# A change to a kernel

A Trainium2 kernel in Tile for eight cores. Each change is traced through the code before it is run; then its result is given, and at the end why.

## The inputs

From the reference program:

~~~python
D_MODEL = 1024
BATCH = 1
SEQ = 256
DEPTH = 2
GRID_W = 64
NA_HEADS = 8
NA_HEAD_DIM = 64
NA_WIDTH = NA_HEADS * NA_HEAD_DIM
NA_KH_MAX = 8
NA_KW = 16
FN_GROUPS = 8
FN_GROUP_DIM = 64
FN_WIDTH = FN_GROUPS * FN_GROUP_DIM
LRU_BLOCKS = 8
LRU_BLOCK_DIM = 64
LRU_WIDTH = LRU_BLOCKS * LRU_BLOCK_DIM
LRU_C = 8.0
CONV_W = 4
CONV_PAD_LEFT = 2
N_BRANCH = 3
BRANCH_WIDTH = 512
SPLITS = [NA_WIDTH, 2 * NA_WIDTH, 3 * NA_WIDTH, 3 * NA_WIDTH + FN_WIDTH,
          3 * NA_WIDTH + FN_WIDTH + LRU_WIDTH, 3 * NA_WIDTH + FN_WIDTH + 2 * LRU_WIDTH]
IN_COLS = 3 * NA_WIDTH + FN_WIDTH + 2 * LRU_WIDTH + N_BRANCH * D_MODEL
D_FF = 3 * D_MODEL
N_EXPERTS = 8
TOP_K = 2
D_FF_EXPERT = D_FF // TOP_K
N_DENSE = (DEPTH + 1) // 2
N_MOE = DEPTH // 2
RMS_EPS = 1e-6
kernel_name = 'hybrid_na_fnet_rglru_moe_encoder'
_drawn_inputs = setup_float32
def setup_float32(seed: int = 0) -> dict:
    key = jax.random.key(0)
    ks = jax.random.split(key, 24)
    f32 = jnp.float32
    def nrm(kk, shape, scale):
        return jax.random.normal(kk, shape, f32) * scale
    a_c = jax.random.uniform(ks[11], (DEPTH, 2, LRU_WIDTH), f32, 0.9, 0.999)
    a_base = a_c ** (1.0 / LRU_C)
    lru_lambda = jnp.log(a_base) - jnp.log1p(-a_base)
    return {
        'x': nrm(ks[0], (BATCH, SEQ, D_MODEL), 1.0),
        'norm_mix_g': 1.0 + nrm(ks[1], (DEPTH, D_MODEL), 0.02),
        'w_in': nrm(ks[2], (DEPTH, D_MODEL, IN_COLS), D_MODEL ** -0.5),
        'b_in': nrm(ks[3], (DEPTH, IN_COLS), 0.02),
        'na_rpb': nrm(ks[4], (DEPTH, NA_HEADS, 2 * NA_KH_MAX - 1, 2 * NA_KW - 1), 0.02),
        'conv_w': nrm(ks[5], (DEPTH, CONV_W, LRU_WIDTH), CONV_W ** -0.5),
        'conv_b': nrm(ks[6], (DEPTH, LRU_WIDTH), 0.02),
        'lru_wa': nrm(ks[7], (DEPTH, 2, LRU_BLOCKS, LRU_BLOCK_DIM, LRU_BLOCK_DIM), LRU_BLOCK_DIM ** -0.5),
        'lru_ba': nrm(ks[8], (DEPTH, 2, LRU_WIDTH), 0.02),
        'lru_wx': nrm(ks[9], (DEPTH, 2, LRU_BLOCKS, LRU_BLOCK_DIM, LRU_BLOCK_DIM), LRU_BLOCK_DIM ** -0.5),
        'lru_bx': nrm(ks[10], (DEPTH, 2, LRU_WIDTH), 0.02),
        'lru_lambda': lru_lambda,
        'w_branch': nrm(ks[12], (DEPTH, N_BRANCH, BRANCH_WIDTH, D_MODEL), BRANCH_WIDTH ** -0.5),
        'w_out': nrm(ks[13], (DEPTH, D_MODEL, D_MODEL), D_MODEL ** -0.5),
        'norm_ffn_g': 1.0 + nrm(ks[14], (DEPTH, D_MODEL), 0.02),
        'ffn_w_gu': nrm(ks[15], (N_DENSE, D_MODEL, 2 * D_FF), D_MODEL ** -0.5),
        'ffn_w_down': nrm(ks[16], (N_DENSE, D_FF, D_MODEL), D_FF ** -0.5),
        'router_w': nrm(ks[17], (N_MOE, D_MODEL, N_EXPERTS), D_MODEL ** -0.5),
        'moe_w_gu': nrm(ks[18], (N_MOE, N_EXPERTS, D_MODEL, 2 * D_FF_EXPERT), D_MODEL ** -0.5),
        'moe_w_down': nrm(ks[19], (N_MOE, N_EXPERTS, D_FF_EXPERT, D_MODEL), D_FF_EXPERT ** -0.5),
        'final_g': 1.0 + nrm(ks[20], (D_MODEL,), 0.02),
    }
def setup_float32(seed=0):
    import zlib
    import numpy as np
    out = dict(_drawn_inputs(seed))
    spreads = {}
    factors = {'na_rpb': 14.599, 'lru_ba': 26.001, 'lru_bx': 7.631, 'final_g': 8.692}
    for name, (base, spread) in spreads.items():
        noise = np.random.default_rng([zlib.crc32(name.encode()), seed]).standard_normal(out[name].shape)
        drawn = base * np.exp(spread * noise) if base else spread * noise
        out[name] = __import__('jax').numpy.asarray(drawn.astype(out[name].dtype))
    for name, factor in factors.items():
        out[name] = (out[name] * factor).astype(out[name].dtype)
    return out
def setup_inputs():
    return {k: jnp.asarray(v).astype(jnp.bfloat16) for k, v in setup_float32(0).items()}
~~~

## The kernel

This version passes the check below. Parts that the changes do not touch are left out, as marked.

~~~python
import contextlib
import numpy as np
import concourse.bass as bass
from concourse import mybir
BF = mybir.dt.bfloat16
F16 = mybir.dt.float16
F32 = mybir.dt.float32
ALU = mybir.AluOpType
AF = mybir.ActivationFunctionType
RG = [list(range(8))]
ALL = ("core_a", "core_b", "hbm")
CAP = 96
def input_shard_spec():
    return {
        "na_rpb": (None, ALL, None, None),
        "conv_w": (None, None, ALL),
        "conv_b": (None, ALL),
        "lru_wa": (None, None, ALL, None, None),
        "lru_wx": (None, None, ALL, None, None),
        "lru_ba": (None, None, ALL),
        "lru_bx": (None, None, ALL),
        "lru_lambda": (None, None, ALL),
# ... lines 23 to 45 left out
def kernel(tc, ins, outs):
    nc = tc.nc
    out = outs[0]
    T = _tables()
    dr = {k: nc.inline_tensor(v, name="tbl_" + k) for k, v in T.items()}
    pid = nc.partition_id()
    with contextlib.ExitStack() as es:
# ... lines 53 to 55 left out
        pp = es.enter_context(tc.psum_pool(name="pp", bufs=7))
        pw = es.enter_context(tc.psum_pool(name="pw", bufs=1))
        def W(shape, dt, name, tag=None):
            return wp.tile(shape, dt, name=name, tag=tag or name)
        def S(shape, dt, name, bufs=1, tag=None):
            return ap.tile(shape, dt, name=name, tag=tag or name, bufs=bufs)
        def PS(shape=(128, 512), dt=F32):
            return pp.tile(list(shape), dt, name="bank", tag="bank")
        es.enter_context(tc.manual_schedule(engines={mybir.EngineType.PE, mybir.EngineType.Pool}))
        sy, sc, ve, po, pe = nc.sync, nc.scalar, nc.vector, nc.gpsimd, nc.tensor
        def after(dma, inst):
            tc.add_manual_dep(dma.ins, inst.ins.name,
                              mybir.DependencyInfo(mybir.DependencyClass.Sync, mybir.DependencyReason.DATA))
# ... lines 69 to 71 left out
        ident = W([128, 128], F16, "ident")
        def where(out_, in_, pattern, base, mult, op, fill=0.0):
            po.affine_select(out=out_, in_=in_, pattern=pattern, compare_op=op, fill=fill, base=base, channel_multiplier=mult)
        where(identb[:], one16[:], [[-1, 128]], 0, 1, ALU.is_equal)
        where(ident[:], one16[:], [[-1, 128]], 0, 1, ALU.is_equal)
        xt = S([128, 2, 1024], BF, "xt", tag="rcv")
        for h in range(2):
            sy.dma_start(out=xt[:, h], in_=ins["x"][0, h * 128:h * 128 + 128, :])
        gn = W([128, 2, 8], BF, "gn")
        sc.dma_start(out=gn[:], in_=ins["norm_mix_g"].rearrange("l (p s) -> p l s", s=8))
        wa = [W([128, 8, 7, 64], BF, f"wa{l}") for l in range(2)]
        wg = [W([128, 8, 3, 128], BF, f"wg{l}") for l in range(2)]
        wb, wo = {}, {}
        SEG = {"q": 0, "k": 1, "v": 2, "uf": 3, "ux": 4, "ug": 5}
        PLACE = [("ux", 0), ("q", 2), ("uf", 3), ("k", 4), ("ug", 5), ("v", 6)]
        win = [ins["w_in"][l].rearrange("(p s) c -> p s c", s=8) for l in range(2)]
        def load_wa(l, nm):
            pl = dict(PLACE)[nm]
            return sy.dma_start(out=wa[l][:, :, pl, :], in_=win[l][:, :, bass.ds(pid * 64 + SEG[nm] * 512, 64)])
        def load_wg(l, k):
            return sy.dma_start(out=wg[l][:, :, k, :], in_=win[l][:, :, bass.ds(pid * 128 + 3072 + k * 1024, 128)])
        def load_wb(l):
            wb[l] = W([128, 3, 4, 128], BF, f"wb{l}", tag="wb")
            return sy.dma_start(out=wb[l][:], in_=ins["w_branch"][l].rearrange("k (p s) c -> p k s c", s=4))
# ... lines 96 to 99 left out
        cb = W([128, 2], BF, "cb")
        lrp = W([128, 3, 2], BF, "lrp")
        def load_lrp(j, nm):
            po.dma_start(out=lrp[:, j, :], in_=ins[nm].rearrange("l a d -> (a d) l"))
        load_lrp(0, "lru_lambda")
        for h in range(2):
            po.dma_start(out=cw[h * 64:h * 64 + 64], in_=ins["conv_w"].rearrange("l t d -> d l t"))
        braw = W([128, 2, 2, 64], BF, "braw")
        for j, nm in enumerate(("lru_wa", "lru_wx")):
            po.dma_start(out=braw[:, j], in_=ins[nm].rearrange("l a o c d -> (a o c) l d"))
        for j, nm in ((1, "lru_ba"), (2, "lru_bx")):
            load_lrp(j, nm)
        brow = W([1, 2, 6, 64], BF, "brow")
        load_wa(0, "ux")
        sy.dma_start(out=brow[:, 0], in_=ins["b_in"][0:1, 0:3072].rearrange("o (g r) -> o g r", g=6)[:, :, bass.ds(pid * 64, 64)])
        for nm in ("q", "uf", "k"):
            load_wa(0, nm)
        for h in range(2):
# ... lines 118 to 121 left out
        def load_rb(l):
            return sy.dma_start(out=rb[:, l], in_=bass.AP(rpt, l * 465 + 4 * 31 - 48, [[1, 64], [31, 7], [1, 64]]))
# ... lines 124 to 126 left out
        sy.dma_start(out=dft[:], in_=dr["dft"][:, :])
# ... lines 128 to 133 left out
        for j, nm in enumerate(("norm_ffn_g", "norm_mix_g")):
# ... lines 135 to 156 left out
        fg = W([128, 128], BF, "fg")
# ... lines 158 to 178 left out
        late += [lambda: sy.dma_start(out=fg[:], in_=ins["final_g"][bass.ds(pid * 128, 128)].rearrange("(o c) -> o c", o=1).to_broadcast([128, 128]))]
        def release(n, inst):
            for _ in range(n):
                if late:
                    after(late.pop(0)(), inst)
        ones = W([128, 128], BF, "ones")
        ve.memset(ones[:], 1.0)
        ones32 = W([128, 128], F32, "ones32")
        ve.memset(ones32[:], 1.0)
        row1 = W([128, 256], F16, "row1")
        ve.memset(row1[:], 1.0)
        half = W([128, 2], F32, "half")
        ve.memset(half[:], -0.5)
        gnf = W([128, 8], F32, "gnf")
        ve.tensor_copy(gnf[:], gn[:, 0, :])
        uxp = S([128, 259], F16, "uxp")
        ve.memset(uxp[:], 0.0)
        uxb = W([128, 2, 259], F16, "uxb")
        ve.memset(uxb[:], 0.0)
        bd = W([128, 2, 2, 128], BF, "bd")
        ve.memset(bd[:], 0.0)
        def behind(second, first):
            tc.add_manual_dep(second.ins, first.ins.name,
                              mybir.DependencyInfo(mybir.DependencyClass.NoSync, mybir.DependencyReason.DATA))
        turn = [0]
        st = {}
        def entry(*dsts):
            turn[0] += 1
            cm = tc.collective(replica_groups=RG, shared_outs=list(dsts), sems=len(dsts), stream=("even", "odd")[turn[0] % 2])
            return cm, cm.__enter__()
        def bcast(*jobs, entered=None):
            cm, cc = entered or entry(*[j[0] for j in jobs])
            incs = []
            for i, (dst, src, pattern, sizes, form) in enumerate(jobs):
                incs.append(cc.remote_dma_broadcast_einops(dst, src, remote_sem=cc.sems[i], sizes=sizes, **{form: pattern}))
            for i, j in enumerate(jobs):
                cc.wait_inc(cc.sems[i], incs[i], acquire=[j[0]])
            cm.__exit__(None, None, None)
        def r_cols(ssum):
            ms = S([128, 2], F32, "ms")
            ims = ve.tensor_scalar(ms[:], ssum, 1.0 / 1024, 1e-6, ALU.mult, ALU.add)
            rc = S([128, 2], F32, "rc")
            po.tensor_tensor(rc[:], ms[:], half[:], ALU.pow)
            return ms, rc, ims
        def r_diag(ms, rc, want_rms):
            dr_ = S([128, 2, 128], F32, "dr")
            for h in range(2):
                st["dr"] = ve.tensor_scalar(dr_[:, h, :], ident[:], rc[:, h:h + 1], None, ALU.mult)
            if not want_rms:
                return dr_, None
            rm_ = S([128, 2], F32, "rmsc")
            ve.tensor_tensor(rm_[:], ms[:], rc[:], ALU.mult)
            dm = S([128, 2, 128], F16, "dm")
            for h in range(2):
                ve.tensor_scalar(dm[:, h, :], ident[:], rm_[:, h:h + 1], None, ALU.mult)
            return dr_, dm
        def r_spread(dr_):
            pr = PS()
            pe.matmul(pr[:, 0:256], ones32[:], dr_[:].rearrange("p a b -> p (a b)"), start=True, stop=True)
            r = S([128, 256], F32, "r")
            sc.activation(r[:], pr[:, 0:256], AF.Copy)
            return pr, r
        def residual(pds, hown, gcol, n, mm, meanwhile=None):
            hn = S([128, 256], F32, "hown", bufs=2)
            sso = S([128, 2], F32, "sso")
            xg = S([128, 2, 8, 128], F16, "xg", bufs=2)
            pss = PS()
            jobs = []
            sqs = []
            for t in range(2):
                mm(t)
                tok = slice(t * 128, t * 128 + 128)
                ve.scalar_tensor_tensor(hn[:, tok], pds[t][:, 0:128], 0.5, hown[:, tok], ALU.mult, ALU.add)
                x16 = S([128, 128], F16, f"x16{t}", bufs=2)
                ve.tensor_scalar(x16[:], hn[:, tok], gcol, None, ALU.mult)
                sq = S([128, 128], BF, f"sqo{t}")
                sc.activation(sq[:], hn[:, tok], AF.Square)
                sqs.append(sq)
                jobs.append((xg[:, t], x16[:], "R (d s) f -> S (R d) s f", {"s": 8}, "repeat"))
            fill(x16[:], 2, 128)
            for t in range(2):
                pe.matmul(pss[:, t:t + 1], sqs[t][:], ones[:, 0:1], start=True, stop=True)
            release(n, ve.tensor_copy(sso[:], pss[:, 0:2]))
            ssa = S([128, 8, 2], F32, "ssa")
            jobs.append((ssa[:], sso[:], "R p f -> S p R f", None, "repeat"))
            bcast(*jobs)
            if meanwhile is not None:
                meanwhile()
                fill(x16[:], 6, 128)
            else:
                fill(x16[:], 12, 128)
            ssum = S([128, 2], F32, "ssum")
            ve.tensor_reduce(ssum[:], ssa[:].rearrange("p r h -> p h r"), axis=mybir.AxisListType.X, op=ALU.add)
            return xg, ssum, hn
        scrap = pw.tile([128, 512], F32, name="scrap")
        def fill(src, n, w=256):
            for _ in range(n):
                pe.matmul(scrap[:, 0:w], ident[0:src.shape[0], :], src, start=True, stop=True)
        def mixer(l, xg, rcs, st, gcol, n0, n1, n2, n3, hook):
            w = wa[l]
            ms, rc, _ = rcs
            def half(ps, c0, t, stop=False):
                for s in range(8):
                    lh = w[:, s, c0:c0 + 2, :].rearrange("p a b -> p (a b)")
                    i_ = pe.matmul(ps[:, t * 128:t * 128 + 128], lh, xg[:, t, s, :], start=(t == 0 and s == 0), stop=(stop and t == 1 and s == 7))
                return i_
            def whole(ps, c0, stop=False):
                for s in range(8):
                    lh = w[:, s, c0:c0 + 2, :].rearrange("p a b -> p (a b)")
                    i_ = pe.matmul(ps[:, 0:256], lh, xg[:, :, s, :], start=(s == 0), stop=(stop and s == 7))
                return i_
            def close(ps, c0):
                lh = brep[:, l, c0:c0 + 2, :].rearrange("p a b -> p (a b)")
                for h in range(2):
                    pe.matmul(ps[:, h * 128:h * 128 + 128], lh, dm[:, h, :], start=False, stop=(h == 1))
            def value(h):
                for s in range(8):
                    pe.matmul(pv[:, h, 0:64], xg[:, h, s, :], w[:, s, 6, :], start=(s == 0), stop=(s == 7))
            p3 = PS()
            pc = PS()
            release(n0, whole(p3, 0, True) if l == 0 else half(p3, 0, 0))
            def conv(src, first):
                for t in range(4):
                    pe.matmul(pc[:, 0:256], dg[:, l, t, :], src[:, t:t + 256], start=(first and t == 0), stop=(not first and t == 3))
            if l == 0:
                drd, dm = rr0
                prep_cols(0)
                pr, r = r_spread(drd)
                hook(0)
                ve.tensor_tensor(uxp[0:64, 2:258], p3[0:64, 0:256], r[0:64], ALU.mult)
                ve.tensor_tensor(uxp[64:128, 256:0:-1], p3[64:128, 0:256], r[64:128], ALU.mult)
                p1 = PS()
                whole(p1, 2)
                close(p1, 2)
                conv(uxb[:, 0], True)
                p2 = PS()
                whole(p2, 4)
                close(p2, 4)
                hook(1)
                conv(uxp, False)
                pv = PS((128, 2, 256))
                value(0)
                value(1)
            else:
                p1 = PS()
                half(p1, 2, 0)
                pv = PS((128, 2, 256))
                value(0)
                half(p3, 0, 1, True)
                p3s = S([128, 256], F32, "p3s")
                sc.activation(p3s[:], p3[:, 0:256], AF.Copy)
                conv(uxb[:, 1], True)
                drd, dm = r_diag(ms, rc, True)
                pr, r = r_spread(drd)
                half(p1, 2, 1)
                close(p1, 2)
                p2 = PS()
                whole(p2, 4)
                close(p2, 4)
                ve.tensor_tensor(uxp[0:64, 2:258], p3s[0:64], pr[0:64, 0:256], ALU.mult)
                ve.tensor_tensor(uxp[64:128, 256:0:-1], p3s[64:128], pr[64:128, 0:256], ALU.mult)
                conv(uxp, False)
                value(1)
            vt = S([128, 2, 64], F16, "vt")
            for h in range(2):
                sc.activation(vt[:, h, :], pv[:, h, 0:64], AF.Copy, scale=rc[:, h:h + 1])
            qf = S([128, 256], F16, "qf")
            iqf = ve.tensor_tensor(qf[:], p1[:, 0:256], r[:], ALU.mult)
            if l == 0:
                behind(ve.tensor_copy(cbf[:], cb[:]), iqf)
            c = S([128, 256], F16, "c")
            ve.tensor_scalar(c[:], pc[:, 0:256], cbf[:, l:l + 1], None, ALU.add)
            kg = S([128, 256], F16, "kg")
            ve.tensor_tensor(kg[:], p2[:, 0:256], r[:], ALU.mult)
            prr = PS((128, 2, 256))
            for j in range(2):
                pe.matmul(prr[:, j, :], bd[:, j, l, :], c[:], start=True, stop=True)
            yAB = S([128, 4, 2, 256], F16, "yAB")
            yC = S([128, 4, 256], F16, "yC")
# ... lines 358 to 368 left out
            tg = S([128, 256], F32, "tg")
            sc.activation(tg[64:128], u2[64:128], AF.Tanh, scale=0.7978845608028654)
            pS = PS((128, 2, 256))
            for qt in range(2):
                pe.matmul(pS[:, qt, :], qf[0:64, qt * 128:qt * 128 + 128], kg[0:64, :], start=True, stop=True)
            sm = S([128, 2, 256], F32, "sm")
            mx = S([128, 2], F32, "mx")
            for qt in range(2):
                j = 2 - 2 * qt
                ve.tensor_tensor_reduce(sm[:, qt, :], pS[:, qt, :], bias8[:, l, j:j + 4, :].rearrange("p a b -> p (a b)"), 1.0, -3e38, ALU.add, ALU.max, mx[:, qt:qt + 1])
            nm = S([128, 2], F32, "nm")
            pr_ = S([128, 2, 256], F16, "pr_")
# ... lines 381 to 425 left out
            mul = S([128, 256], F32, "mul")
            imul = sc.activation(mul[:], om[:], AF.Sqrt, scale=0.25)
            iy = sc.activation(yab[:, 1, :], pB[0:64, 0:256], AF.Copy)
            behind(iy, imul)
            iy2 = sc.activation(yab[:, 0, :], py[0:64, 0:256], AF.Identity, bias=bv[:, l:l + 1])
            behind(iy2, iy)
            gl = S([128, 256], F32, "gl")
            behind(ve.scalar_tensor_tensor(gl[64:128], tg[64:128], 1.0, u, ALU.add, ALU.mult), ip)
            bt = S([128, 256], F32, "bt")
            ve.tensor_tensor(bt[:], mul[:], ic[:], ALU.mult)
# ... lines 436 to 450 left out
            for k in range(3):
                behind(sc.activation(gt[:, k, :], gs[:, k, :], AF.Tanh, scale=0.5, bias=bgh[:, l, k:k + 1]), iy2)
            fill(hs[:], 6)
            pk = [PS((128, 4, 128)) for t in range(2)]
            pk2 = PS((128, 4, 128))
            mall = S([128, 2, 8, 128], F16, "mall")
            m = S([128, 2, 3, 128], F16, "m")
            def branch(t, k):
                for s in range(4):
                    rhs = yC[:, s, t * 128:t * 128 + 128] if k == 2 else yAB[:, s, k, t * 128:t * 128 + 128]
                    dst = pk2[:, t, :] if k == 2 else pk[t][:, k, :]
                    pe.matmul(dst, wb[l][:, k, s, :], rhs, start=(s == 0), stop=(s == 3))
            for t in range(2):
                tok = slice(t * 128, t * 128 + 128)
                branch(t, 0)
                branch(t, 1)
                ve.scalar_tensor_tensor(m[:, t, 0:2], gt[:, 0:2, tok], 1.0, pk[t][:, 0:2, :], ALU.add, ALU.mult)
                im = ve.tensor_tensor(m[:, t, 0, :], m[:, t, 0, :], m[:, t, 1, :], ALU.add)
            jobs = []
            for t in range(2):
                tok = slice(t * 128, t * 128 + 128)
                branch(t, 2)
                behind(ve.scalar_tensor_tensor(m[:, t, 2], gt[:, 2, tok], 1.0, pk2[:, t, :], ALU.add, ALU.mult), im)
                im = ve.tensor_tensor(m[:, t, 0, :], m[:, t, 0, :], m[:, t, 2, :], ALU.add)
                jobs.append((mall[:, t], m[:, t, 0, :], "R (d s) f -> S (R d) s f", {"s": 8}, "repeat"))
            release(n2, im)
            bcast(*jobs)
            fill(m[:, 0, 0, :], 20, 128)
            pds = [PS() for t in range(2)]
            def mm(t):
                for s in range(8):
                    pe.matmul(pds[t][:, 0:128], wo[l][:, s, :], mall[:, t, s, :], start=(s == 0), stop=(s == 7))
            return residual(pds, st["hown"], gcol(), n3, mm)
        ssum = S([128, 2], F32, "ssum")
        sqj = S([128, 1024], BF, "sqj", tag="part")
        for h in range(2):
            isq = sc.activation(sqj[:], xt[:, h, :], AF.Square, accum_out=ssum[:, h:h + 1])
        rcs0 = r_cols(ssum[:])
        xg = S([128, 2, 8, 128], F16, "xg", bufs=2)
        def spin(n):
            for _ in range(n):
                pe.matmul(scrap[:, 0:128], ones[:], ones[:], start=True, stop=True)
        spin(24)
        SB = ((0, 1, 2), (3, 4, 5), (6, 7))
        pxs = [PS((128, 4, 2, 128), BF) for _ in SB]
        for h in range(2):
            for px, ss_ in zip(pxs, SB):
                for k, s in enumerate(ss_):
                    pe.transpose(px[:, k, h, :], xt[:, h, s:1024:8], identb[:])
        spin(12)
        for b, (px, ss_) in enumerate(zip(pxs, SB)):
            for k, s in enumerate(ss_):
                if b == 2:
                    behind(sc.activation(xg[:, :, s, :], px[:, k], AF.Copy, scale=gnf[:, s:s + 1]), isq)
                else:
                    ie = ve.tensor_scalar(xg[:, :, s, :], px[:, k], gnf[:, s:s + 1], None, ALU.mult)
                    if b:
                        behind(ie, rcs0[2])
        lf = W([128, 2], F32, "lf")
        neg = W([128, 2], F32, "neg")
        ab = W([128, 2], F32, "ab")
# ... lines 512 to 514 left out
        def softplus_head():
            ve.tensor_copy(lf[:], lrp[:, 0, :])
            ve.tensor_scalar(neg[:], lf[:], -1.0, None, ALU.mult)
            ve.tensor_tensor(ab[:], lf[:], neg[:], ALU.min)
            ve.tensor_scalar(sp4[:], neg[:], 0.0, 4.0, ALU.max, ALU.mult)
            ew = W([128, 2], F32, "ew")
            sc.activation(ew[:], ab[:], AF.Exp)
            den = W([128, 2], F32, "den")
            ve.tensor_scalar(den[:], ew[:], 2.0, None, ALU.add)
            return ew, den
        def softplus_tail(ew, den):
            ve.reciprocal(den[:], den[:])
            ve.tensor_tensor(sv[:], ew[:], den[:], ALU.mult)
            s2 = W([128, 2], F32, "s2")
            ve.tensor_tensor(s2[:], sv[:], sv[:], ALU.mult)
            poly = W([128, 2], F32, "poly")
            ve.tensor_scalar(poly[:], s2[:], 1.0 / 15, None, ALU.mult)
            for cc in (13, 11, 9, 7, 5, 3):
                ve.scalar_tensor_tensor(poly[:], poly[:], 1.0 / cc, s2[:], ALU.add, ALU.mult)
            ve.scalar_tensor_tensor(poly[:], poly[:], 1.0, sv[:], ALU.add, ALU.mult)
            ve.scalar_tensor_tensor(sp4[:], poly[:], 8.0, sp4[:], ALU.mult, ALU.add)
            ve.tensor_scalar(nsp4[:], sp4[:], -1.0, None, ALU.mult)
        softplus_tail(*softplus_head())
        rr0 = r_diag(rcs0[0], rcs0[1], True)
        cwf = W([128, 2, 4], F16, "cwf")
        po.tensor_copy(cwf[0:64], cw[0:64])
        po.tensor_copy(cwf[64:128], cw[64:128, :, ::-1])
        dg = W([128, 2, 4, 128], F16, "dg")
        def make_dg(l):
            return ve.tensor_tensor(dg[:, l], ident[:].rearrange("p (o c) -> p o c", o=1).to_broadcast([128, 4, 128]),
                                    cwf[:, l, :].rearrange("p (t o) -> p t o", o=1).to_broadcast([128, 4, 128]), ALU.mult)
        ve.tensor_copy(wa[0][:, :, 1, :], wa[0][:, :, 0, :])
        behind(make_dg(0), st["dr"])
        for a in range(2):
            po.tensor_copy(bd[a * 64:a * 64 + 64, :, :, a * 64:a * 64 + 64], braw[a * 64:a * 64 + 64])
        cbf = W([128, 2], F32, "cbf")
        lbh = W([128, 3, 2], F32, "lbh")
        po.tensor_scalar(lbh[:], lrp[:], 0.5, None, ALU.mult)
        bgh = W([128, 2, 3], F32, "bgh")
        brep = W([128, 2, 7, 64], BF, "brep")
        bias8 = W([128, 2, 6, 64], F32, "bias8")
        bv = W([64, 2], F32, "bv")
        def prep_cols(l):
            pbx = PS()
            for h in range(2):
                pe.matmul(pbx[h * 64:h * 64 + 64, 0:1], brow[0:1, l, SEG["ux"], :], ones[0:1, 0:1], start=True, stop=True)
            pe.matmul(pbx[0:64, 1:2], brow[0:1, l, SEG["v"], :], ones[0:1, 0:1], start=True, stop=True)
            bux = S([128, 1], F32, "bux")
            behind(ve.tensor_copy(bux[:], pbx[:, 0:1]), st["dr"])
            ve.tensor_copy(bv[:, l:l + 1], pbx[0:64, 1:2])
            for lo, hi, o in ((0, 64, 2), (64, 128, 1)):
                ve.tensor_scalar(uxb[lo:hi, l, o:o + 256], row1[lo:hi], bux[lo:hi], None, ALU.mult)
        def prep_bias(l):
            pb = PS()
            for nm, pl in PLACE + [("ux", 1)]:
                pe.matmul(pb[:, pl * 64:pl * 64 + 64], ones[0:1, :], brow[0:1, l, SEG[nm], :], start=True, stop=True)
            sc.activation(brep[:, l].rearrange("p a b -> p (a b)"), pb[:, 0:448], AF.Copy)
        def prep_rpb(l):
            prb = PS((128, 8, 64))
            for h in range(2):
                pe.matmul(prb[h * 64:h * 64 + 64, 0:6, :].rearrange("p a b -> p (a b)"), flip[:], rb[:, l, 1 - h:7 - h, :].rearrange("p a b -> p (a b)"), start=True, stop=True)
            ve.scalar_tensor_tensor(bias8[:, l], prb[:, 0:6, :], 8.0, msk[:].rearrange("p (o c) -> p o c", o=1).to_broadcast([128, 6, 64]), ALU.mult, ALU.add)
        gow = W([128, 2, 2], F32, "gow")
        def hook0(i):
            if i == 0:
                prep_bias(0)
                where(flip[:], one16[0:64, 0:64], [[1, 64]], -63, 1, ALU.is_equal)
                po.tensor_scalar(ii[:].rearrange("p a b -> p (a b)"), ident[:], 0.5, None, ALU.mult)
                po.memset(msk[:], 0.0)
                for h in range(2):
                    ph = slice(h * 64, h * 64 + 64)
                    where(msk[ph, 0:48], msk[ph, 0:48], [[1, 48]], 8, -1, ALU.is_ge, -1e30)
                    where(msk[ph, 16:64], msk[ph, 16:64], [[-1, 48]], -8, 1, ALU.is_gt, -1e30)
                po.tensor_scalar(ncds[:], cds[:], -1.0, None, ALU.mult)
            elif i == 1:
                prep_rpb(0)
            else:
                hown = S([128, 256], F32, "hown", bufs=2)
                px = PS((128, 4, 256), BF)
                for h in range(2):
                    pe.transpose(px[:, 0, h * 128:h * 128 + 128], xt[:, h, bass.ds(pid * 128, 128)], identb[:])
                behind(ve.tensor_copy(hown[:], px[:, 0, :]), st["yc"])
                po.tensor_copy(gow[:], gor[:])
                po.tensor_scalar(bgh[:], bgr[:], 0.5, None, ALU.mult)
                st["hown"] = hown
        xg, ssum, hown = mixer(0, xg, rcs0, st, lambda: gow[:, 0, 0:1], 2, 2, 1, 9, hook0)
        ms, rc, _ = r_cols(ssum[:])
        acts = []
        jobs = []
        for i in range(3):
            pgu = PS((128, 2, 256))
# ... lines 606 to 632 left out
        pds = [PS() for t in range(2)]
        for i in range(2):
            for t in range(2):
                for s in range(8):
                    pe.matmul(pds[t][:, 0:128], fdn[:, s, i, :], acts[i][:, s, t * 128:t * 128 + 128], start=(i == 0 and s == 0), stop=False)
        def mm(t):
            for s in range(8):
                pe.matmul(pds[t][:, 0:128], fdn[:, s, 2, :], acts[2][:, s, t * 128:t * 128 + 128], start=False, stop=(s == 7))
        def next_layer():
            prep_cols(1)
            prep_bias(1)
            prep_rpb(1)
            behind(make_dg(1), im)
            behind(ve.tensor_copy(wa[1][:, :, 1, :], wa[1][:, :, 0, :]), im)
        xg, ssum, hown = residual(pds, hown, gow[:, 1, 1:2], 14, mm, next_layer)
        st["hown"] = hown
        xg, ssum, hown = mixer(1, xg, r_cols(ssum[:]), st, lambda: gow[:, 0, 1:2], 0, 3, 2, 2, lambda i: None)
        ms, rc, ims = r_cols(ssum[:])
        pl = PS((128, 2, 256))
        for h in range(2):
            for s in range(8):
# ... lines 654 to 666 left out
        lo = S([128, 2, 8], F32, "lo")
# ... lines 668 to 686 left out
        def combine():
# ... lines 688 to 693 left out
            ve.tensor_tensor(d[:], d[:], mk[:], ALU.mult)
        def gather(c0):
            pg = S([128, 2, CAP], F16, "pg")
            for h in range(2):
# ... lines 698 to 712 left out
            return xsel
        def scatter_matrix(c0, tag="pct"):
            pcw = S([128, 2, CAP], F16, "pcw")
            ppc = PS((128, 1024), F16)
# ... lines 717 to 736 left out
        def expert_down(ae, pct, put):
            pys = [PS() for _ in range(4)]
            for e, span in [(0, range(6)), (1, range(6))] + [(e, (i,)) for i in range(6, 12) for e in range(2)]:
                for i in span:
                    for q in range(2):
                        o = e * 512 + q * 256
                        pe.matmul(pys[2 * e + q][0:CAP, 0:256], ae[:, i, :], mdn[i][:, o:o + 256], start=(i == 0), stop=(i == 11))
            for e in range(2):
                ye = S([128, 512], F16, "ye", bufs=2)
                sc.activation(ye[0:CAP, 0:256], pys[2 * e][0:CAP, 0:256], AF.Copy)
                ve.tensor_copy(ye[0:CAP, 256:512], pys[2 * e + 1][0:CAP, 0:256])
                for h in range(2):
                    pq = PS()
                    pe.matmul(pq[:], pct[0:CAP, h * 128:h * 128 + 128], ye[0:CAP, :], start=True, stop=True)
                    put(e, h, pq)
        xsel = gather(0)
        combine()
        h16 = S([128, 256], F16, "h16")
# ... lines 755 to 758 left out
        rcm = S([128, 8, 256], F16, "rcm", tag="rcv")
        def cols(t):
            return t[:].rearrange("p (a b) -> p a b", b=128)
        def put_copy(e, h, pq):
            if h:
                sc.activation(parts[:, 4 * e:4 * e + 4, h, :], cols(pq), AF.Copy)
            else:
                ve.tensor_copy(parts[:, 4 * e:4 * e + 4, h, :], cols(pq))
        pz = PS()
        ET = mybir.EngineType
        n_own = nc.values_load(cnt[0:1, 0:1], engines=[ET.PE, ET.Activation, ET.DVE, ET.Pool, ET.SP], min_val=0, max_val=256)
        def put_add(e, h, pq):
            ve.tensor_tensor(parts[:, 4 * e:4 * e + 4, h, :], cols(pq), parts[:, 4 * e:4 * e + 4, h, :], ALU.add)
# ... lines 772 to 778 left out
        with arm.Else():
            expert_down(ae, pct, put_copy)
        bcast((rcm[:], parts[:].rearrange("p s h d -> p s (h d)"), "R p S f -> S p R f", None, "rearrange"))
        for h in range(2):
            pe.matmul(pz[:, h * 128:h * 128 + 128], h16[:, h * 128:h * 128 + 128], ident[:], start=(h == 0), stop=False)
        for q in range(8):
            pe.matmul(pz[:, 0:256], ident[:], rcm[:, q, :], start=False, stop=(q == 7))
        zs = S([128, 2], F32, "zs")
        zz = S([128, 2, 128], F32, "zz")
        zf = S([128, 2, 128], F16, "zf")
        sc.activation(zz[:, 0, :], pz[:, 0:128], AF.Square, accum_out=zs[:, 0:1])
        for h in range(2):
            ve.tensor_tensor(zf[:, h, :], pz[:, h * 128:h * 128 + 128], fg[:], ALU.mult)
        sc.activation(zz[:, 1, :], pz[:, 128:256], AF.Square, accum_out=zs[:, 1:2])
        zall = S([128, 2, 8, 128], F16, "zall", tag="mall")
        zsa = S([128, 8, 2], F32, "zsa")
        ov = out[0].rearrange("(h p) f -> h p f", h=2)
# ... lines 796 to 812 left out
~~~

## The check

Each version is built for the chip and then run in the instruction-level simulator with its race detector on. The run must end, and the outputs must be finite and agree with the reference within bounds. A version can fail by a data race, a semaphore race, a deadlock, NaN or inf, wrong values, a read of memory that it has not written, or a refusal by the build. The simulator fills memory that was never written with NaN and refuses most reads of bytes that still belong to an earlier tile. Tile gives a tile its slot at its first write; tiles of one tag take their slots in the order in which the code first writes them, while other ready work may be reordered; a deadlock over slots is found when the kernel is built. The race detector takes semaphore waits and drains, with what follows from them, as order. Queue order serves between TensorE's matmuls and transposes, except in the row-tile case below; on another engine it does not order a compute instruction's write after an earlier compute instruction's read, whatever the distance. It also counts as data races, when nothing orders them, two engines on one PSUM bank and 32-partition quadrant, reads included; two matmuls from different row tiles of one tiling mode into one bank and quadrant; and two Pool instructions in which different Q7 cores both read or both write the same 16 partitions, the cores being counted from each operand's start partition. A wait on an engine's compute instruction covers its earlier compute instructions. Most reads of SBUF or PSUM bytes last written under another tensor's name are refused, padding included.

## Change 1, to the kernel above

~~~diff
--- before.py
+++ after.py
@@ -78,7 +78,7 @@
         for h in range(2):
             sy.dma_start(out=xt[:, h], in_=ins["x"][0, h * 128:h * 128 + 128, :])
         gn = W([128, 2, 8], BF, "gn")
-        sc.dma_start(out=gn[:], in_=ins["norm_mix_g"].rearrange("l (p s) -> p l s", s=8))
+        sy.dma_start(out=gn[:], in_=ins["norm_mix_g"].rearrange("l (p s) -> p l s", s=8))
         wa = [W([128, 8, 7, 64], BF, f"wa{l}") for l in range(2)]
         wg = [W([128, 8, 3, 128], BF, f"wg{l}") for l in range(2)]
         wb, wo = {}, {}
@@ -107,8 +107,6 @@
         braw = W([128, 2, 2, 64], BF, "braw")
         for j, nm in enumerate(("lru_wa", "lru_wx")):
             po.dma_start(out=braw[:, j], in_=ins[nm].rearrange("l a o c d -> (a o c) l d"))
-        for j, nm in ((1, "lru_ba"), (2, "lru_bx")):
-            load_lrp(j, nm)
         brow = W([1, 2, 6, 64], BF, "brow")
         load_wa(0, "ux")
         sy.dma_start(out=brow[:, 0], in_=ins["b_in"][0:1, 0:3072].rearrange("o (g r) -> o g r", g=6)[:, :, bass.ds(pid * 64, 64)])
@@ -185,16 +183,12 @@
         ve.memset(ones[:], 1.0)
         ones32 = W([128, 128], F32, "ones32")
         ve.memset(ones32[:], 1.0)
-        row1 = W([128, 256], F16, "row1")
-        ve.memset(row1[:], 1.0)
         half = W([128, 2], F32, "half")
         ve.memset(half[:], -0.5)
         gnf = W([128, 8], F32, "gnf")
         ve.tensor_copy(gnf[:], gn[:, 0, :])
         uxp = S([128, 259], F16, "uxp")
         ve.memset(uxp[:], 0.0)
-        uxb = W([128, 2, 259], F16, "uxb")
-        ve.memset(uxb[:], 0.0)
         bd = W([128, 2, 2, 128], BF, "bd")
         ve.memset(bd[:], 0.0)
         def behind(second, first):
@@ -214,9 +208,7 @@
             for i, j in enumerate(jobs):
                 cc.wait_inc(cc.sems[i], incs[i], acquire=[j[0]])
             cm.__exit__(None, None, None)
-        def r_cols(ssum):
-            ms = S([128, 2], F32, "ms")
-            ims = ve.tensor_scalar(ms[:], ssum, 1.0 / 1024, 1e-6, ALU.mult, ALU.add)
+        def r_pow(ms, ims):
             rc = S([128, 2], F32, "rc")
             po.tensor_tensor(rc[:], ms[:], half[:], ALU.pow)
             return ms, rc, ims
@@ -258,7 +250,7 @@
             fill(x16[:], 2, 128)
             for t in range(2):
                 pe.matmul(pss[:, t:t + 1], sqs[t][:], ones[:, 0:1], start=True, stop=True)
-            release(n, ve.tensor_copy(sso[:], pss[:, 0:2]))
+            release(n, ve.tensor_scalar(sso[:], pss[:, 0:2], 1.0 / 1024, 1e-6 / 8, ALU.mult, ALU.add))
             ssa = S([128, 8, 2], F32, "ssa")
             jobs.append((ssa[:], sso[:], "R p f -> S p R f", None, "repeat"))
             bcast(*jobs)
@@ -267,9 +259,9 @@
                 fill(x16[:], 6, 128)
             else:
                 fill(x16[:], 12, 128)
-            ssum = S([128, 2], F32, "ssum")
-            ve.tensor_reduce(ssum[:], ssa[:].rearrange("p r h -> p h r"), axis=mybir.AxisListType.X, op=ALU.add)
-            return xg, ssum, hn
+            ms = S([128, 2], F32, "ms")
+            ims = ve.tensor_reduce(ms[:], ssa[:].rearrange("p r h -> p h r"), axis=mybir.AxisListType.X, op=ALU.add)
+            return xg, r_pow(ms, ims), hn
         scrap = pw.tile([128, 512], F32, name="scrap")
         def fill(src, n, w=256):
             for _ in range(n):
@@ -277,15 +269,15 @@
         def mixer(l, xg, rcs, st, gcol, n0, n1, n2, n3, hook):
             w = wa[l]
             ms, rc, _ = rcs
-            def half(ps, c0, t, stop=False):
+            def half(ps, c0, t):
                 for s in range(8):
                     lh = w[:, s, c0:c0 + 2, :].rearrange("p a b -> p (a b)")
-                    i_ = pe.matmul(ps[:, t * 128:t * 128 + 128], lh, xg[:, t, s, :], start=(t == 0 and s == 0), stop=(stop and t == 1 and s == 7))
+                    i_ = pe.matmul(ps[:, t * 128:t * 128 + 128], lh, xg[:, t, s, :], start=(t == 0 and s == 0), stop=False)
                 return i_
-            def whole(ps, c0, stop=False):
+            def whole(ps, c0):
                 for s in range(8):
                     lh = w[:, s, c0:c0 + 2, :].rearrange("p a b -> p (a b)")
-                    i_ = pe.matmul(ps[:, 0:256], lh, xg[:, :, s, :], start=(s == 0), stop=(stop and s == 7))
+                    i_ = pe.matmul(ps[:, 0:256], lh, xg[:, :, s, :], start=(s == 0), stop=False)
                 return i_
             def close(ps, c0):
                 lh = brep[:, l, c0:c0 + 2, :].rearrange("p a b -> p (a b)")
@@ -293,61 +285,54 @@
                     pe.matmul(ps[:, h * 128:h * 128 + 128], lh, dm[:, h, :], start=False, stop=(h == 1))
             def value(h):
                 for s in range(8):
-                    pe.matmul(pv[:, h, 0:64], xg[:, h, s, :], w[:, s, 6, :], start=(s == 0), stop=(s == 7))
+                    pe.matmul(pv[:, h, 0:64], xg[:, h, s, :], w[:, s, 6, :], start=(h == 0 and s == 0), stop=False)
+            def close_value():
+                for h in range(2):
+                    pe.matmul(pv[:, h, 0:64], dm[:, h, :], brep[:, l, 6, :], start=False, stop=(h == 1))
+            def conv():
+                pc = PS()
+                for h, sl, fl in ((0, slice(2, 258), slice(0, 64)), (1, slice(256, 0, -1), slice(64, 128))):
+                    ve.tensor_tensor(uxp[fl, sl], p3[fl, 0:256], r[fl], ALU.mult)
+                for t in range(4):
+                    pe.matmul(pc[:, 0:256], dg[:, l, t, :], uxp[:, t:t + 256], start=(t == 0), stop=(t == 3))
+                return pc
             p3 = PS()
-            pc = PS()
-            release(n0, whole(p3, 0, True) if l == 0 else half(p3, 0, 0))
-            def conv(src, first):
-                for t in range(4):
-                    pe.matmul(pc[:, 0:256], dg[:, l, t, :], src[:, t:t + 256], start=(first and t == 0), stop=(not first and t == 3))
+            p1 = PS()
+            p2 = PS()
+            pv = PS((128, 2, 256))
             if l == 0:
                 drd, dm = rr0
-                prep_cols(0)
+                release(n0, whole(p3, 0))
+                prep_bias(0)
                 pr, r = r_spread(drd)
+                close(p3, 0)
                 hook(0)
-                ve.tensor_tensor(uxp[0:64, 2:258], p3[0:64, 0:256], r[0:64], ALU.mult)
-                ve.tensor_tensor(uxp[64:128, 256:0:-1], p3[64:128, 0:256], r[64:128], ALU.mult)
-                p1 = PS()
                 whole(p1, 2)
                 close(p1, 2)
-                conv(uxb[:, 0], True)
-                p2 = PS()
+                pc = conv()
+                hook(1)
                 whole(p2, 4)
                 close(p2, 4)
-                hook(1)
-                conv(uxp, False)
-                pv = PS((128, 2, 256))
-                value(0)
-                value(1)
             else:
-                p1 = PS()
-                half(p1, 2, 0)
-                pv = PS((128, 2, 256))
-                value(0)
-                half(p3, 0, 1, True)
-                p3s = S([128, 256], F32, "p3s")
-                sc.activation(p3s[:], p3[:, 0:256], AF.Copy)
-                conv(uxb[:, 1], True)
+                for t in range(2):
+                    i_ = half(p3, 0, t)
+                    half(p1, 2, t)
+                    half(p2, 4, t)
+                    if t == 0:
+                        release(n0, i_)
+                        value(0)
                 drd, dm = r_diag(ms, rc, True)
                 pr, r = r_spread(drd)
-                half(p1, 2, 1)
+                close(p3, 0)
                 close(p1, 2)
-                p2 = PS()
-                whole(p2, 4)
                 close(p2, 4)
-                ve.tensor_tensor(uxp[0:64, 2:258], p3s[0:64], pr[0:64, 0:256], ALU.mult)
-                ve.tensor_tensor(uxp[64:128, 256:0:-1], p3s[64:128], pr[64:128, 0:256], ALU.mult)
-                conv(uxp, False)
                 value(1)
-            vt = S([128, 2, 64], F16, "vt")
-            for h in range(2):
-                sc.activation(vt[:, h, :], pv[:, h, 0:64], AF.Copy, scale=rc[:, h:h + 1])
-            qf = S([128, 256], F16, "qf")
-            iqf = ve.tensor_tensor(qf[:], p1[:, 0:256], r[:], ALU.mult)
-            if l == 0:
-                behind(ve.tensor_copy(cbf[:], cb[:]), iqf)
+                close_value()
+                pc = conv()
             c = S([128, 256], F16, "c")
             ve.tensor_scalar(c[:], pc[:, 0:256], cbf[:, l:l + 1], None, ALU.add)
+            qf = S([128, 256], F16, "qf")
+            ve.tensor_tensor(qf[:], p1[:, 0:256], r[:], ALU.mult)
             kg = S([128, 256], F16, "kg")
             ve.tensor_tensor(kg[:], p2[:, 0:256], r[:], ALU.mult)
             prr = PS((128, 2, 256))
@@ -371,6 +356,13 @@
             pS = PS((128, 2, 256))
             for qt in range(2):
                 pe.matmul(pS[:, qt, :], qf[0:64, qt * 128:qt * 128 + 128], kg[0:64, :], start=True, stop=True)
+            if l == 0:
+                value(0)
+                value(1)
+                close_value()
+            vt = S([128, 2, 64], F16, "vt")
+            for h in range(2):
+                sc.activation(vt[:, h, :], pv[:, h, 0:64], AF.Copy, scale=rc[:, h:h + 1])
             sm = S([128, 2, 256], F32, "sm")
             mx = S([128, 2], F32, "mx")
             for qt in range(2):
@@ -427,7 +419,7 @@
             imul = sc.activation(mul[:], om[:], AF.Sqrt, scale=0.25)
             iy = sc.activation(yab[:, 1, :], pB[0:64, 0:256], AF.Copy)
             behind(iy, imul)
-            iy2 = sc.activation(yab[:, 0, :], py[0:64, 0:256], AF.Identity, bias=bv[:, l:l + 1])
+            iy2 = sc.activation(yab[:, 0, :], py[0:64, 0:256], AF.Copy)
             behind(iy2, iy)
             gl = S([128, 256], F32, "gl")
             behind(ve.scalar_tensor_tensor(gl[64:128], tg[64:128], 1.0, u, ALU.add, ALU.mult), ip)
@@ -452,27 +444,32 @@
                 behind(sc.activation(gt[:, k, :], gs[:, k, :], AF.Tanh, scale=0.5, bias=bgh[:, l, k:k + 1]), iy2)
             fill(hs[:], 6)
             pk = [PS((128, 4, 128)) for t in range(2)]
-            pk2 = PS((128, 4, 128))
+            pk2 = [PS() for t in range(2)]
             mall = S([128, 2, 8, 128], F16, "mall")
             m = S([128, 2, 3, 128], F16, "m")
+            toks = [slice(t * 128, t * 128 + 128) for t in range(2)]
             def branch(t, k):
                 for s in range(4):
-                    rhs = yC[:, s, t * 128:t * 128 + 128] if k == 2 else yAB[:, s, k, t * 128:t * 128 + 128]
-                    dst = pk2[:, t, :] if k == 2 else pk[t][:, k, :]
+                    rhs = yC[:, s, toks[t]] if k == 2 else yAB[:, s, k, toks[t]]
+                    dst = pk2[t][:, 0:128] if k == 2 else pk[t][:, k, :]
                     pe.matmul(dst, wb[l][:, k, s, :], rhs, start=(s == 0), stop=(s == 3))
             for t in range(2):
-                tok = slice(t * 128, t * 128 + 128)
                 branch(t, 0)
                 branch(t, 1)
-                ve.scalar_tensor_tensor(m[:, t, 0:2], gt[:, 0:2, tok], 1.0, pk[t][:, 0:2, :], ALU.add, ALU.mult)
-                im = ve.tensor_tensor(m[:, t, 0, :], m[:, t, 0, :], m[:, t, 1, :], ALU.add)
-            jobs = []
-            for t in range(2):
-                tok = slice(t * 128, t * 128 + 128)
-                branch(t, 2)
-                behind(ve.scalar_tensor_tensor(m[:, t, 2], gt[:, 2, tok], 1.0, pk2[:, t, :], ALU.add, ALU.mult), im)
-                im = ve.tensor_tensor(m[:, t, 0, :], m[:, t, 0, :], m[:, t, 2, :], ALU.add)
-                jobs.append((mall[:, t], m[:, t, 0, :], "R (d s) f -> S (R d) s f", {"s": 8}, "repeat"))
+            branch(0, 2)
+            branch(1, 2)
+            def gated(t):
+                return ve.scalar_tensor_tensor(m[:, t, 0:2], gt[:, 0:2, toks[t]], 1.0, pk[t][:, 0:2, :], ALU.add, ALU.mult)
+            def gated2(t):
+                return ve.scalar_tensor_tensor(m[:, t, 2], gt[:, 2, toks[t]], 1.0, pk2[t][:, 0:128], ALU.add, ALU.mult)
+            def add(t, k):
+                return ve.tensor_tensor(m[:, t, 0, :], m[:, t, 0, :], m[:, t, k, :], ALU.add)
+            im = gated(0)
+            for step in (lambda: gated(1), lambda: add(0, 1), lambda: gated2(0), lambda: add(1, 1), lambda: add(0, 2), lambda: gated2(1), lambda: add(1, 2)):
+                nxt = step()
+                behind(nxt, im)
+                im = nxt
+            jobs = [(mall[:, t], m[:, t, 0, :], "R (d s) f -> S (R d) s f", {"s": 8}, "repeat") for t in range(2)]
             release(n2, im)
             bcast(*jobs)
             fill(m[:, 0, 0, :], 20, 128)
@@ -483,9 +480,13 @@
             return residual(pds, st["hown"], gcol(), n3, mm)
         ssum = S([128, 2], F32, "ssum")
         sqj = S([128, 1024], BF, "sqj", tag="part")
-        for h in range(2):
-            isq = sc.activation(sqj[:], xt[:, h, :], AF.Square, accum_out=ssum[:, h:h + 1])
-        rcs0 = r_cols(ssum[:])
+        sqk = S([128, 1024], BF, "sqk", tag="mall")
+        isq = sc.activation(sqj[:], xt[:, 0, :], AF.Square, accum_out=ssum[:, 0:1])
+        ve.tensor_tensor_reduce(sqk[:], xt[:, 1, :], xt[:, 1, :], 1.0, 0.0, ALU.mult, ALU.add, ssum[:, 1:2])
+        ms0 = S([128, 2], F32, "ms")
+        rcs0 = r_pow(ms0, ve.tensor_scalar(ms0[:], ssum[:], 1.0 / 1024, 1e-6, ALU.mult, ALU.add))
+        for j, nm in ((1, "lru_ba"), (2, "lru_bx")):
+            load_lrp(j, nm)
         xg = S([128, 2, 8, 128], F16, "xg", bufs=2)
         def spin(n):
             for _ in range(n):
@@ -497,15 +498,14 @@
             for px, ss_ in zip(pxs, SB):
                 for k, s in enumerate(ss_):
                     pe.transpose(px[:, k, h, :], xt[:, h, s:1024:8], identb[:])
-        spin(12)
+        spin(2)
         for b, (px, ss_) in enumerate(zip(pxs, SB)):
             for k, s in enumerate(ss_):
-                if b == 2:
+                if b == 0 or s == 6:
                     behind(sc.activation(xg[:, :, s, :], px[:, k], AF.Copy, scale=gnf[:, s:s + 1]), isq)
                 else:
                     ie = ve.tensor_scalar(xg[:, :, s, :], px[:, k], gnf[:, s:s + 1], None, ALU.mult)
-                    if b:
-                        behind(ie, rcs0[2])
+                    behind(ie, rcs0[2])
         lf = W([128, 2], F32, "lf")
         neg = W([128, 2], F32, "neg")
         ab = W([128, 2], F32, "ab")
@@ -536,34 +536,25 @@
             ve.tensor_scalar(nsp4[:], sp4[:], -1.0, None, ALU.mult)
         softplus_tail(*softplus_head())
         rr0 = r_diag(rcs0[0], rcs0[1], True)
-        cwf = W([128, 2, 4], F16, "cwf")
+        cwf = W([128, 2, 4], F32, "cwf")
         po.tensor_copy(cwf[0:64], cw[0:64])
         po.tensor_copy(cwf[64:128], cw[64:128, :, ::-1])
         dg = W([128, 2, 4, 128], F16, "dg")
         def make_dg(l):
-            return ve.tensor_tensor(dg[:, l], ident[:].rearrange("p (o c) -> p o c", o=1).to_broadcast([128, 4, 128]),
-                                    cwf[:, l, :].rearrange("p (t o) -> p t o", o=1).to_broadcast([128, 4, 128]), ALU.mult)
+            for t in range(4):
+                idg = sc.activation(dg[:, l, t, :], ident[:], AF.Copy, scale=cwf[:, l, t:t + 1])
+            return idg
         ve.tensor_copy(wa[0][:, :, 1, :], wa[0][:, :, 0, :])
-        behind(make_dg(0), st["dr"])
+        make_dg(0)
         for a in range(2):
             po.tensor_copy(bd[a * 64:a * 64 + 64, :, :, a * 64:a * 64 + 64], braw[a * 64:a * 64 + 64])
         cbf = W([128, 2], F32, "cbf")
+        po.tensor_copy(cbf[:], cb[:])
         lbh = W([128, 3, 2], F32, "lbh")
         po.tensor_scalar(lbh[:], lrp[:], 0.5, None, ALU.mult)
         bgh = W([128, 2, 3], F32, "bgh")
         brep = W([128, 2, 7, 64], BF, "brep")
         bias8 = W([128, 2, 6, 64], F32, "bias8")
-        bv = W([64, 2], F32, "bv")
-        def prep_cols(l):
-            pbx = PS()
-            for h in range(2):
-                pe.matmul(pbx[h * 64:h * 64 + 64, 0:1], brow[0:1, l, SEG["ux"], :], ones[0:1, 0:1], start=True, stop=True)
-            pe.matmul(pbx[0:64, 1:2], brow[0:1, l, SEG["v"], :], ones[0:1, 0:1], start=True, stop=True)
-            bux = S([128, 1], F32, "bux")
-            behind(ve.tensor_copy(bux[:], pbx[:, 0:1]), st["dr"])
-            ve.tensor_copy(bv[:, l:l + 1], pbx[0:64, 1:2])
-            for lo, hi, o in ((0, 64, 2), (64, 128, 1)):
-                ve.tensor_scalar(uxb[lo:hi, l, o:o + 256], row1[lo:hi], bux[lo:hi], None, ALU.mult)
         def prep_bias(l):
             pb = PS()
             for nm, pl in PLACE + [("ux", 1)]:
@@ -577,7 +568,6 @@
         gow = W([128, 2, 2], F32, "gow")
         def hook0(i):
             if i == 0:
-                prep_bias(0)
                 where(flip[:], one16[0:64, 0:64], [[1, 64]], -63, 1, ALU.is_equal)
                 po.tensor_scalar(ii[:].rearrange("p a b -> p (a b)"), ident[:], 0.5, None, ALU.mult)
                 po.memset(msk[:], 0.0)
@@ -597,8 +587,8 @@
                 po.tensor_copy(gow[:], gor[:])
                 po.tensor_scalar(bgh[:], bgr[:], 0.5, None, ALU.mult)
                 st["hown"] = hown
-        xg, ssum, hown = mixer(0, xg, rcs0, st, lambda: gow[:, 0, 0:1], 2, 2, 1, 9, hook0)
-        ms, rc, _ = r_cols(ssum[:])
+        xg, rcs, hown = mixer(0, xg, rcs0, st, lambda: gow[:, 0, 0:1], 2, 2, 1, 9, hook0)
+        ms, rc, _ = rcs
         acts = []
         jobs = []
         for i in range(3):
@@ -639,15 +629,14 @@
             for s in range(8):
                 pe.matmul(pds[t][:, 0:128], fdn[:, s, 2, :], acts[2][:, s, t * 128:t * 128 + 128], start=False, stop=(s == 7))
         def next_layer():
-            prep_cols(1)
             prep_bias(1)
             prep_rpb(1)
-            behind(make_dg(1), im)
+            make_dg(1)
             behind(ve.tensor_copy(wa[1][:, :, 1, :], wa[1][:, :, 0, :]), im)
-        xg, ssum, hown = residual(pds, hown, gow[:, 1, 1:2], 14, mm, next_layer)
+        xg, rcs, hown = residual(pds, hown, gow[:, 1, 1:2], 14, mm, next_layer)
         st["hown"] = hown
-        xg, ssum, hown = mixer(1, xg, r_cols(ssum[:]), st, lambda: gow[:, 0, 1:2], 0, 3, 2, 2, lambda i: None)
-        ms, rc, ims = r_cols(ssum[:])
+        xg, rcs, hown = mixer(1, xg, rcs, st, lambda: gow[:, 0, 1:2], 0, 3, 2, 2, lambda i: None)
+        ms, rc, ims = rcs
         pl = PS((128, 2, 256))
         for h in range(2):
             for s in range(8):
@@ -764,7 +753,9 @@
                 sc.activation(parts[:, 4 * e:4 * e + 4, h, :], cols(pq), AF.Copy)
             else:
                 ve.tensor_copy(parts[:, 4 * e:4 * e + 4, h, :], cols(pq))
-        pz = PS()
+        pz = [PS() for h in range(2)]
+        for h in range(2):
+            pe.matmul(pz[h][:, 0:128], h16[:, h * 128:h * 128 + 128], ident[:], start=True, stop=False)
         ET = mybir.EngineType
         n_own = nc.values_load(cnt[0:1, 0:1], engines=[ET.PE, ET.Activation, ET.DVE, ET.Pool, ET.SP], min_val=0, max_val=256)
         def put_add(e, h, pq):
@@ -780,16 +771,14 @@
             expert_down(ae, pct, put_copy)
         bcast((rcm[:], parts[:].rearrange("p s h d -> p s (h d)"), "R p S f -> S p R f", None, "rearrange"))
         for h in range(2):
-            pe.matmul(pz[:, h * 128:h * 128 + 128], h16[:, h * 128:h * 128 + 128], ident[:], start=(h == 0), stop=False)
-        for q in range(8):
-            pe.matmul(pz[:, 0:256], ident[:], rcm[:, q, :], start=False, stop=(q == 7))
+            for q in range(8):
+                pe.matmul(pz[h][:, 0:128], ident[:], rcm[:, q, h * 128:h * 128 + 128], start=False, stop=(q == 7))
         zs = S([128, 2], F32, "zs")
         zz = S([128, 2, 128], F32, "zz")
         zf = S([128, 2, 128], F16, "zf")
-        sc.activation(zz[:, 0, :], pz[:, 0:128], AF.Square, accum_out=zs[:, 0:1])
-        for h in range(2):
-            ve.tensor_tensor(zf[:, h, :], pz[:, h * 128:h * 128 + 128], fg[:], ALU.mult)
-        sc.activation(zz[:, 1, :], pz[:, 128:256], AF.Square, accum_out=zs[:, 1:2])
+        for h in range(2):
+            sc.activation(zz[:, h, :], pz[h][:, 0:128], AF.Square, accum_out=zs[:, h:h + 1])
+            ve.tensor_tensor(zf[:, h, :], pz[h][:, 0:128], fg[:], ALU.mult)
         zall = S([128, 2, 8, 128], F16, "zall", tag="mall")
         zsa = S([128, 8, 2], F32, "zsa")
         ov = out[0].rearrange("(h p) f -> h p f", h=2)
~~~

### Trace

1. Hunks in order.
   - `gn` load: `sc` to `sy`. `lru_ba`/`lru_bx` loads move behind the first `pow`.
   - `row1`, `uxb`, `prep_cols`, `bv`, `p3s` go.
   - `r_cols` becomes `r_pow`. `residual` scales before the exchange and returns `(ms, rc, ims)`.
   - `half`, `whole`, `value` never stop. New `close_value`, new `conv()` with its own `pc`.
   - Mixer order is rewritten. Layer 0 computes `pv` after `pS`; `yab[:,0]` loses its bias.
   - `pk2` becomes two banks; a chain of `behind` covers eight DVE steps.
   - Start: `sqk` in tag "mall", a DVE square; evacuation of `pxs` is split anew.
   - `cwf` is F32, `make_dg` runs on ACT, `cbf` copies on Pool.
   - `pz` becomes two banks, opened before the If.

2. Are removed names still used? Printed users of `uxb`, `row1`, `bux`, `bv` and `p3s` all go with them. `behind(make_dg(0), st["dr"])` is gone too. `im` in `next_layer` still serves the `wa[1]` copy. The printed `r_cols` callers are all replaced.

3. Normalisation. Each core sends ss/1024 + 1e-6/8, and `tensor_reduce` sums eight of them, giving mean + 1e-6, the old value. `r_pow` reads the outer `half` tile; the function `half` is local to `mixer`. The start applies `1.0 / 1024, 1e-6` once to the full sum, since `xt` holds all 1024 columns. These agree.

4. Start squares. `tensor_tensor_reduce(sqk, xt1, xt1, 1.0, 0.0, mult, add, ssum[:,1:2])` has the argument order of the printed max use, with seed 0. Both inputs are SBUF starting at partition 0, so the quadrant rule holds, and the accumulator is F32. `ssum` columns 0 and 1 are written by ACT and DVE, and `ms0` reads both. `sqk` takes 1024*2 = 2048 B in a slot that `mall` sizes at 2*8*128*2 = 4096 B. It is never read; the first `mall` comes much later, as a `shared_outs` tile behind its release.

5. Evacuation. Bank 0 (s=0..2) goes to ACT, bank 1 (3..5) to DVE, and in bank 2 s=6 goes to ACT, s=7 to DVE. Can two engines meet in bank 2? Both are reads of one tile `px`, and the PSUM page of the Trainium skill makes even read against read a collision. Tile orders any two-engine pair on one bank within a tensor, and neither instruction is in a critical section. Could the `behind` edges oppose that? s=6 follows `isq`, s=7 follows `rcs0[2]`, which needs `isq`; no cycle. All eight columns of `xg` are written.

6. Ux bias. Old: u = p3*r plus a separate constant convolution. New: `close(p3, 0)` adds `brep[:, l, 0:2]` times diagonal `dm`. Column tok gets b*rms(tok), and times r gives b, as rms = ms*rc and r = rc. `brep` places 0 and 1 are written by `PLACE` ux 0 plus `("ux", 1)`, 7*64 = 448 columns. In layer 0 `prep_bias(0)` precedes the close; in layer 1 `next_layer` wrote it. The slices are 2..257 forward and 256..1 backward as before. Edge zeros of `uxp` come from the memset and stay intact, so padding matches.

7. V bias. `close_value`: lhsT `dm[:, h, :]`, rhs `brep[:, l, 6, :]`, output [128 tokens, 64] = rms(tok)*b. The `rc` scale then leaves b in `vt`. The old code added `bv` to `py` after attention; the two agree if the weights sum to 1, which the old placement already presumes for the reference's v bias. Normalisation lines are left out.

8. Accumulation bits for `pv`. The only start is h=0, s=0; it clears the whole bank in all four quadrants (M = 128). h=0 writes columns 0..63, then h=1 writes 256..319 without start, where bits are clear, so it overwrites once and adds after. `close_value` adds to both, with stop on the last. In layer 1 the matmuls between `value(0)` and `value(1)` go to p3, p1, p2 and pr, other banks. For p3, p1 and p2 in `half`: start at t=0, s=0 only; t=1 uses columns 128..255, bits clear. `whole` then close is likewise sound.

9. Slots, seven banks. Layer 0 first writes: p3, pb, pr, p1, pc, prb, p2. pb leaves after `brep`, pr after `r`, p3 after `conv`, prb after `bias8`. Then come prr and pS, before pv. At pv the printed holders are at most prb, pc, p1, p2, prr, pS, and their printed readers (`bias8`, `c`, `qf`, `kg`, `sm`) need nothing PE issues later. Layer 1: p3, p1, p2, pv, pr, pc makes six. No slot waits on a later matmul in printed lines.

10. Branch end: pk 2, pk2 2, later pds 2, which is six. The DVE steps are gated(0), gated(1), add(0,1), gated2(0), add(1,1), add(0,2), gated2(1), add(1,2). Each sum reads terms already made: t=0 gets 1 then 2, t=1 likewise. PE has issued all branches in order, so no cycle with the NoSync edges. One edge stands out: `behind(add(1, 2), gated2(1))` is NoSync over a real read after write on `m[:, 1, 2]`. Would the manual edge displace the traced one? The earlier pairs, such as add(0,2) to gated2(1), touch different bytes; only this last pair overlaps. The documented meaning of a NoSync edge is an added ordering, while data dependences come from access history; nothing printed makes it replace one. This remains the item with least proof.

11. Taps. `cwf` is a [128,1] F32 scale to ACT, legal, and `dg` is F16 as before. Four calls per layer write t=0..3. The two Pool copies write partitions 0..63 and 64..127 of `cwf`, separate bytes; `cw` halves are read disjointly. `cbf` is written by one 128-partition Pool copy before the mixer reads it; `cb` has no other printed Pool reader. `lrp` columns 1, 2 load before `lbh` reads all; `softplus_head` reads column 0, loaded early.

12. Tiles with one buffer. `rc` of layer 0 is last read by `vt`, before `residual` writes the next. `dm` serves `close_value` before layer 1's `r_diag` rewrites it. The first FFN's `rc` users trace before the next `residual`.

13. `pz`. pz[0] and pz[1] start from `h16` in their own banks and stay open over the If. In `expert_down`: 4 pys + 2 pz + 1 pq = 7. pq for e=0, h=0 fits; h=1 waits only for `put`, which needs the earlier pq alone, and pys[0], pys[1] are already free through `ye`. In the If arm, parts of which are left out, gather, scatter and expert_up have five banks; their demand is not visible. Afterwards eight `rcm[:, q, h*128...]` matmuls add per half with stop at q=7, the same sum as before. ACT squares and DVE products on one bank are both reads of `pz[h]`, which Tile orders.

14. `gn` on the SP queue has its own completion wait before `gnf`. SBUF use falls (uxb 1036 B, row1 512 B gone, cwf +16 B).

15. Weighing: no fault is established. Remaining risks are the NoSync edge over a real dependence (a possible race) and the two `pz` banks held through the unseen arm (a possible deadlock). The riskiest new access is `close_value` adding into `pv`, closed by `start=(h == 0 and s == 0)`. The forecast is a pass.

Verdict before the run: it passes the check (chance of passing: 80 in 100).

### Result

The version deadlocked.

~~~text
concourse.bass_interp.DeadlockException: Deadlock detected!
Tile bank_1683 (needed by I-1682, BassTileConditionalBlock from kernel.py::763) is waiting for a slot of tag 'bank' (without tag= or offset=, a tile's tag is its name) of pool 'pp' (bufs=7); only 2 of that tag's slots are held (by bank_1664, bank_1665), but this control-flow block can't start until as many are free as its body uses.
If the tiles on a line above must be live at the same time, raise bufs= for their tag or give some of them another tag.
Core 0, ins I-2485, InstRemoteDMABroadcastHostgenTriggerAnt from kernel.py::202 deadlocked waiting for instruction I-1682, BassTileConditionalBlock from kernel.py::763 to start in instruction I-2485
Core 0, ins I-2486, InstRegisterAlu from kernel.py::202 deadlocked waiting for instruction I-2485, InstRemoteDMABroadcastHostgenTriggerAnt from kernel.py::202 to start in instruction I-2486
Core 0, ins I-2487, InstRemoteDMABroadcastHostgenTriggerAnt from kernel.py::207 deadlocked waiting for instruction I-2485, InstRemoteDMABroadcastHostgenTriggerAnt from kernel.py::202 to complete in instruction I-2487
Core 0, ins I-2487, InstRemoteDMABroadcastHostgenTriggerAnt from kernel.py::207 deadlocked waiting for instruction I-2405, InstTensorTensor from kernel.py::762 to complete in instruction I-2487
Core 0, ins I-2487, InstRemoteDMABroadcastHostgenTriggerAnt from kernel.py::207 deadlocked waiting for instruction I-2475, InstActivation from kernel.py::753 to complete in instruction I-2487
Core 0, ins I-2487, InstRemoteDMABroadcastHostgenTriggerAnt from kernel.py::207 deadlocked waiting for instruction I-2402, InstTensorTensor from kernel.py::762 to complete in instruction I-2487
Core 0, ins I-2487, InstRemoteDMABroadcastHostgenTriggerAnt from kernel.py::207 deadlocked waiting for instruction I-2472, InstTensorCopy from kernel.py::755 to complete in instruction I-2487
Core 0, ins I-2487, InstRemoteDMABroadcastHostgenTriggerAnt from kernel.py::20
~~~

## Trying a fix

Step 13 saw it: `pz[0]` and `pz[1]` stay open over the If, whose arm's demand it could not see. They are bank_1664 and bank_1665. Two of 7 slots held leave 5, and conditional block I-1682 needs more. Opening both after the block, as the old `pz` did, restores 7 and keeps the two banks.

~~~diff
--- before.py
+++ after.py
@@ -755,6 +755,4 @@
                 ve.tensor_copy(parts[:, 4 * e:4 * e + 4, h, :], cols(pq))
         pz = [PS() for h in range(2)]
-        for h in range(2):
-            pe.matmul(pz[h][:, 0:128], h16[:, h * 128:h * 128 + 128], ident[:], start=True, stop=False)
         ET = mybir.EngineType
         n_own = nc.values_load(cnt[0:1, 0:1], engines=[ET.PE, ET.Activation, ET.DVE, ET.Pool, ET.SP], min_val=0, max_val=256)
@@ -772,4 +770,5 @@
         bcast((rcm[:], parts[:].rearrange("p s h d -> p s (h d)"), "R p S f -> S p R f", None, "rearrange"))
         for h in range(2):
+            pe.matmul(pz[h][:, 0:128], h16[:, h * 128:h * 128 + 128], ident[:], start=True, stop=False)
             for q in range(8):
                 pe.matmul(pz[h][:, 0:128], ident[:], rcm[:, q, h * 128:h * 128 + 128], start=False, stop=(q == 7))
~~~

Tile gives a slot at the first write, so neither `pz` bank is held when the If starts and its body finds 7 free, as in the passing kernel. Each half then opens, adds eight `rcm` slices and stops: nine matmuls in its own bank. `h16` stays live until after the block, as it did before the change. The deadlock came at the build, so a race or a wrong value elsewhere in the large change could still show; the `cbf` copy moved to Pool is one candidate. Chance of passing: 85 in 100.

The patched version passed the check.

The run confirms that the block starts once `pz` holds nothing and that the rest of the change passes with it, the Pool copy of `cbf` included. It does not show whether the body uses six slots or seven, and the patched version was not run on a chip. The patch cures the fault. It gives up only the early opening: both `h16` products now come after the `bcast`. No other printed tile of the pool needs the same move.

## Why change 1 failed

A slot is given at the first write, and a conditional block starts only when its whole body's demand is free; the check's message states the second half. With five free too few and seven enough, the body uses six or seven. `pz` could not be released first, since its last readers follow the `bcast`, which waits for the block. Before the change `pz = PS()` stood in the same place, but its first write came after the join.

On a chip. The build stops while the instructions are being ordered, so no program exists and nothing reaches a chip.

The trace in hindsight. Step 13 went wrong although it looked at the right place. It saw that `pz` would "stay open over the If" and then added "4 pys + 2 pz + 1 pq = 7". That counts five slots for the body, taken from one point of `expert_down`, while the run shows that the body as a whole uses more than five.

The printed `expert_down` alone first-writes four `pys` and then four `pq`, eight tiles, so five free slots deserved doubt. Eight is not itself the demand, since the patched version passes with seven slots. Whether the sixth slot is needed by `expert_down` or by the arm in the left-out lines is not shown. The sum 7 already left nothing spare. Step 13 also set the other arm's demand aside as not visible, and step 15 kept the place only as "a possible deadlock" behind a pass.

The other named risk, the NoSync edge on `add(1, 2)` in step 10, did not fail: the patched version keeps that chain as it is and passes the check.

To carry over. When a change moves a tile's first write ahead of an If while its last reader stays behind the join, subtract the held slots of its tag from `bufs` and compare with what the whole block body uses, both arms included, not with the live tiles at one point inside one arm. Where part of the body is not printed, the comparison stays open and should not be counted as a pass.
